# A change to a kernel

A Trainium2 kernel in Tile for eight cores. Each change is traced through the code before it is run; then its result is given, and at the end why.

## The inputs

From the reference program:

~~~python
D_MODEL = 2048
BATCH = 1
SEQ = 512
DEPTH = 1
GRID_W = 64
ROPE_THETA = 10000.0
Q_BLOCK = 128
EPS = 1e-6
HEAD_DIM = 128
HA = 8
HKV = 2
G_A = HA // HKV
HB = 8
QK_NOPE = 128
QK_ROPE = 64
V_DIM = 128
KV_RANK = 512
QK_B = QK_NOPE + QK_ROPE
W_QA = HA * HEAD_DIM
W_KA = HKV * HEAD_DIM
W_VA = HKV * HEAD_DIM
W_QB = HB * QK_B
W_CKV = KV_RANK
W_KPE = QK_ROPE
W_IN = W_QA + W_KA + W_VA + W_QB + W_CKV + W_KPE
MIX_A = HA * HEAD_DIM
MIX_B = HB * V_DIM
MIX_W = MIX_A + MIX_B
D_FF = 4 * D_MODEL
N_MOD = 6
kernel_name = "hybrid_gqa_mla_axialrope_block"
_drawn_inputs = setup_float32
def setup_float32(seed: int = 0) -> dict:
    key = jax.random.key(0)
    ks = jax.random.split(key, 20)
    f = jnp.float32
    def w(k, shape, fan_in):
        return jax.random.normal(k, shape, f) * (fan_in ** -0.5)
    def gain(k, shape):
        return 1.0 + 0.05 * jax.random.normal(k, shape, f)
    L = DEPTH
    return {
        "x": jax.random.normal(ks[0], (BATCH, SEQ, D_MODEL), f),
        "c": jax.random.normal(ks[1], (BATCH, D_MODEL), f),
        "w_ada": w(ks[2], (L, D_MODEL, N_MOD * D_MODEL), D_MODEL),
        "b_ada": 0.02 * jax.random.normal(ks[3], (L, N_MOD * D_MODEL), f),
        "g_pre_attn": gain(ks[4], (L, D_MODEL)),
        "w_in": w(ks[5], (L, D_MODEL, W_IN), D_MODEL),
        "g_q_a": gain(ks[6], (L, HEAD_DIM)),
        "g_k_a": gain(ks[7], (L, HEAD_DIM)),
        "g_ckv": gain(ks[8], (L, KV_RANK)),
        "w_kv_b": w(ks[9], (L, KV_RANK, HB * (QK_NOPE + V_DIM)), KV_RANK),
        "g_out_a": gain(ks[10], (L, MIX_A)),
        "g_out_b": gain(ks[11], (L, MIX_B)),
        "w_out": w(ks[12], (L, MIX_W, D_MODEL), MIX_W),
        "g_post_attn": gain(ks[13], (L, D_MODEL)),
        "g_pre_mlp": gain(ks[14], (L, D_MODEL)),
        "w_mlp_in": w(ks[15], (L, D_MODEL, D_FF), D_MODEL),
        "w_mlp_out": w(ks[16], (L, D_FF, D_MODEL), D_FF),
        "g_post_mlp": gain(ks[17], (L, D_MODEL)),
    }
def setup_float32(seed=0):
    import zlib
    import numpy as np
    out = dict(_drawn_inputs(seed))
    spreads = {}
    factors = {'g_pre_attn': 7.518,
     'g_q_a': 8.0,
     'g_k_a': 8.0,
     'g_ckv': 3.505,
     'g_out_a': 3.224,
     'g_out_b': 3.352}
    for name, (base, spread) in spreads.items():
        noise = np.random.default_rng([zlib.crc32(name.encode()), seed]).standard_normal(out[name].shape)
        drawn = base * np.exp(spread * noise) if base else spread * noise
        out[name] = __import__('jax').numpy.asarray(drawn.astype(out[name].dtype))
    for name, factor in factors.items():
        out[name] = (out[name] * factor).astype(out[name].dtype)
    return out
def setup_inputs():
    return {k: jnp.asarray(v).astype(jnp.bfloat16) for k, v in setup_float32(0).items()}
~~~

## The kernel

This version passes the check below.

~~~python
import numpy as np
import ml_dtypes
import concourse.bass as bass
from concourse import mybir
BF = mybir.dt.bfloat16
F32 = mybir.dt.float32
ALU = mybir.AluOpType
ACT = mybir.ActivationFunctionType
AX = mybir.AxisListType
RG = [list(range(8))]
ALL = ("core_a", "core_b", "hbm")
EPS = 1e-6
def input_shard_spec():
    return {
        "w_kv_b": (None, None, ALL),
        "w_mlp_in": (None, None, ALL),
        "w_mlp_out": (None, ALL, None),
    }
def _rope_np(dim):
    t = np.arange(512)
    row, col = (t // 64).astype(np.float32), (t % 64).astype(np.float32)
    half = dim // 2
    inv = np.float32(10000.0) ** (-np.arange(0, half, 2, dtype=np.float32) / np.float32(half))
    ar, ac = row[:, None] * inv, col[:, None] * inv
    ang = np.concatenate([ar, ar, ac, ac], axis=-1).astype(np.float32)
    def lay(a):
        return a.reshape(4, 128, dim).transpose(1, 0, 2).reshape(128, 4 * dim)
    return lay(np.cos(ang)).astype(np.float32), lay(np.sin(ang)).astype(np.float32)
def kernel(tc, ins, outs):
    nc = tc.nc
    V, S, G, T = nc.vector, nc.scalar, nc.gpsimd, nc.tensor
    out = outs[0]
    def gate(later, *earlier, sync=True):
        kind = mybir.DependencyClass.Sync if sync else mybir.DependencyClass.NoSync
        for e in earlier:
            tc.add_manual_dep(later.ins, e.ins.name, mybir.DependencyInfo(kind, mybir.DependencyReason.DATA), reason="pace")
    p = np.arange(128)
    ident = np.eye(128, dtype=np.float32)
    selY = np.zeros((128, 2, 32), np.float32)
    for t in range(2):
        for i in range(16):
            selY[np.arange(8) * 16 + i, t, t * 16 + i] = 1
    selX = np.zeros((8, 128, 2, 32), np.float32)
    for k in range(8):
        for t in range(2):
            for i in range(16):
                selX[k, 16 * k + i, t, 16 * t + i] = 1
    cb = np.concatenate([ident, selY.reshape(128, -1)], 1).astype(ml_dtypes.bfloat16)
    hh = (p[:, None] % 32 == p[None, :] % 32).astype(np.float32)
    cosA, sinA = _rope_np(128)
    cosB, sinB = _rope_np(64)
    cf = np.concatenate([np.full((128, 1), 1 / 16, np.float32), hh], 1).astype(np.float32)
    ctab = np.concatenate([cosA, sinA, cosB, sinB], 1).astype(np.float32)
    d_cb = nc.inline_tensor(cb, name="c_bf")
    d_cf = nc.inline_tensor(cf, name="c_f32")
    d_tab = nc.inline_tensor(ctab, name="c_tab")
    d_sx = nc.inline_tensor(selX.reshape(1024, 64).astype(ml_dtypes.bfloat16), name="c_selx")
    pid = nc.sync.partition_id()
    pidg = nc.gpsimd.partition_id()
    import contextlib
    es = contextlib.ExitStack()
    with es:
        sb = es.enter_context(tc.sbuf_pool(name="sb", bufs=1))
        ovp = es.enter_context(tc.sbuf_pool(name="ov", bufs=1))
        psp = es.enter_context(tc.psum_pool(name="ps", bufs=1))
        K = 1024
        def ov(shape, dt, name, kb):
            return ovp.tile(shape, dt, name=name, tag=name, offset=int(kb * K))
        def st(shape, dt=BF, name=None, tag=None, bufs=1):
            return sb.tile(shape, dt, name=name, tag=tag or name, bufs=bufs)
        def ps(name, shape, dt=F32, tag="acc"):
            return psp.tile(shape, dt, name=name, tag=tag, bufs={"acc": 4, "tp": 2, "sm": 2}[tag])
        def xchg(pairs, stream, **kw):
            with tc.collective(replica_groups=RG, shared_outs=[o[:] for o, _ in pairs], sems=len(pairs), stream=stream) as cc:
                incs = [cc.remote_dma_broadcast_einops(o[:], i, remote_sem=s, **kw) for (o, i), s in zip(pairs, cc.sems)]
                trig = list(cc.triggers)
                for (o, _), s, n in zip(pairs, cc.sems, incs):
                    cc.wait_inc(s, n, acquire=[o[:]])
            return trig
        nc.scalar.preload_act_table_set("natural_log_exp_and_others")
        ET = mybir.EngineType
        es.enter_context(tc.manual_schedule(engines={ET.PE, ET.Activation, ET.DVE, ET.Pool}))
        DS = nc.sync.dma_start
        ct = st([128, 16], BF, "ct")
        DS(out=ct[:], in_=ins["c"][0, :].rearrange("(p j) -> p j", j=16))
        consb = st([128, 192], BF, "consb")
        DS(out=consb[:, 0:128], in_=d_cb[:, 0:128])
        x = ov([128, 4, 2048], BF, "x", 0)
        xin = ins["x"][0].rearrange("(t p) d -> p t d", p=128)
        DS(out=x[:, 0, :], in_=xin[:, 0, :])
        consf = st([128, 129], F32, "consf")
        wa = ins["w_ada"][0].rearrange("(p j) n -> p j n", j=16)
        ada1 = [ov([128, 4, 512], BF, f"ada1_{k}", 64 + 4 * k) for k in range(4)]
        bsl = st([128, 6], BF, "bsl")
        ba = ins["b_ada"][0]
        for k in range(4):
            DS(out=ada1[k][:, :, 0:256], in_=wa[:, 4 * k:4 * k + 4, bass.ds(pid * 256, 256)])
            DS(out=ada1[k][:, :, 256:512], in_=wa[:, 4 * k:4 * k + 4, bass.ds(pid * 256 + 2048, 256)])
            if k == 0:
                DS(out=consf[:, 0:1], in_=d_cf[:, 0:1])
                DS(out=bsl[:, 0:2], in_=ba[bass.ds(pid * 256, 256)].rearrange("(j p) -> p j", p=128))
                DS(out=bsl[:, 2:4], in_=ba[bass.ds(pid * 256 + 2048, 256)].rearrange("(j p) -> p j", p=128))
                DS(out=bsl[:, 4:6], in_=ins["g_pre_attn"][0, bass.ds(pid * 256, 256)].rearrange("(j p) -> p j", p=128))
        for t in range(1, 4):
            DS(out=x[:, t, :], in_=xin[:, t, :])
        eps = st([128, 1], F32, "eps")
        V.memset(eps[:], EPS)
        ones = st([128, 128], BF, "ones")
        V.memset(ones[:], 1.0)
        identb = consb[:, 0:128]
        selYb = consb[:, 128:192].rearrange("p (t m) -> p t m", t=2)
        hhf = consf[:, 1:129]
        s16 = consf[:, 0:1]
        def rstd(o, ss, n, w):
            tmp = st([128, w], F32, "rstdtmp%d" % w, bufs=2)
            S.activation(tmp[:], ss, ACT.Ln, bias=eps[:, 0:1], scale=1.0 / n)
            S.activation(o, tmp[:], ACT.Exp, scale=-0.5)
        ca = st([128, 16], F32, "ca")
        ce = st([128, 16], F32, "ce")
        V.tensor_scalar(ce[:], ct[:], -1.0, 80.0, ALU.mult, ALU.min)
        S.activation(ce[:], ce[:], ACT.Exp)
        V.tensor_scalar(ce[:], ce[:], 1.0, None, ALU.add)
        V.reciprocal(ce[:], ce[:])
        V.tensor_tensor(ca[:], ce[:], ct[:], ALU.mult)
        chi = st([128, 16], BF, "chi")
        clo = st([128, 16], BF, "clo")
        V.tensor_copy(chi[:], ca[:])
        V.tensor_tensor(clo[:], ca[:], chi[:], ALU.subtract)
        crep = st([128, 16, 32], BF, "crep")
        V.tensor_copy(crep[:, :, 0:16], chi[:].unsqueeze(2).broadcast_to([128, 16, 16]))
        V.tensor_copy(crep[:, :, 16:32], clo[:].unsqueeze(2).broadcast_to([128, 16, 16]))
        def matvec(tiles, name):
            acc = ps("mv_" + name, [128, 512], tag="sm")
            for k in range(4):
                for q in range(4):
                    T.matmul(acc[32 * q:32 * q + 32, :], lhsT=crep[:, 4 * k + q, :], rhs=tiles[k][:, q, :],
                             start=(k == 0), stop=(k == 3))
            rows = ov([128, 512], F32, "mvrows" + name, 36 if name == "a" else 29)
            V.tensor_copy(rows[:], acc[:])
            return rows
        n_ev = [0]
        def evac(o, i, scale=None, e=None):
            n_ev[0] += 1
            if e == "S" or (e is None and n_ev[0] % 2):
                if scale is None:
                    return S.copy(o, i)
                return S.activation(o, i, ACT.Copy, scale=scale)
            if scale is None:
                return V.tensor_copy(o, i)
            return V.tensor_scalar(o, i, scale, None, ALU.mult)
        xT = ov([128, 16, 512], BF, "xT", 16)
        ssx = st([128, 4], F32, "ssx")
        rx = st([128, 4], F32, "rx")
        junkx = ov([128, 2048], BF, "junkx", 32)
        junk = st([128, 512], BF, "junk")
        def xsq(t):
            S.activation(junkx[:], x[:, t, :], ACT.Square, accum_out=ssx[:, t:t + 1])
        def xtr(t, gs, e):
            for g in gs:
                tp = ps("xtp", [128, 4, 128], BF, tag="acc")
                for c in range(4):
                    T.transpose(tp[:, c, :], x[:, t, (4 * g + c) * 128:(4 * g + c + 1) * 128], identb)
                evac(xT[:, 4 * g:4 * g + 4, 128 * t:128 * t + 128], tp[:], e=e[g % len(e)])
        xsq(0)
        xtr(0, range(4), "V")
        rows = matvec(ada1, "a")
        mps = ps("mps", [128, 4], tag="sm")
        for k in range(4):
            mpsw = T.matmul(mps[:, k:k + 1], lhsT=rows[:, 128 * k:128 * k + 128], rhs=s16, start=True, stop=True)
        modp = st([128, 4], F32, "modp")
        V.tensor_tensor(modp[:], mps[:], bsl[:, 0:4], ALU.add)
        modw = V.scalar_tensor_tensor(modp[:, 2:4], modp[:, 2:4], 1.0, bsl[:, 4:6], ALU.add, ALU.mult)
        modall = st([128, 8, 4], F32, "modall")
        xchg([(modall, modp[:])], None, repeat="R p f -> S p R f")
        xsq(1)
        xtr(1, range(4), "SV")
        xtr(2, range(4), "SV")
        xtr(3, range(4), "SV")
        shbf = st([128, 16], BF, "shbf")
        V.tensor_copy(shbf[:].rearrange("p (r j) -> p r j", j=2), modall[:, :, 0:2])
        shrep = [shbf[:, c:c + 1].broadcast_to([128, 128]) for c in range(16)]
        W = ov([128, 16, 520], BF, "W", 96)
        wi = ins["w_in"][0].rearrange("(c p) n -> p c n", p=128)
        for k in range(2):
            cs = slice(8 * k, 8 * k + 8)
            for d in (DS(out=W[:, cs, 0:64], in_=wi[:, cs, bass.ds(pid * 64 + 1024, 64)]),
                      DS(out=W[:, cs, 64:128], in_=wi[:, cs, bass.ds(pid * 64 + 3072, 64)]),
                      DS(out=W[:, cs, 128:136], in_=wi[:, cs, bass.ds(pid * 8 + 3584, 8)])):
                gate(d, mpsw)
        gqk = st([128, 2, 128], BF, "gqk")
        DS(out=gqk[:, 0, :], in_=ins["g_q_a"][0, :].partition_broadcast(128))
        DS(out=gqk[:, 1, :], in_=ins["g_k_a"][0, :].partition_broadcast(128))
        selX_ = st([128, 2, 32], BF, "selX")
        DS(out=selX_[:].rearrange("p a b -> p (a b)"), in_=d_sx[bass.ds(pid * 128, 128), :])
        tab = ov([128, 1536], F32, "tab", 112.5)
        DS(out=tab[:], in_=d_tab[:, :])
        DS(out=W[:, :, 136:264], in_=wi[:, :, bass.ds(pid * 128, 128)])
        DS(out=W[:, :, 264:520], in_=wi[:, :, bass.ds(pid * 192 + 1536, 256)])
        gcol = st([128, 2], BF, "gcol")
        DS(out=gcol[:, 0:1], in_=ins["g_out_a"][0, bass.ds(pid * 128, 128)].unsqueeze(1))
        DS(out=gcol[:, 1:2], in_=ins["g_out_b"][0, bass.ds(pid * 128, 128)].unsqueeze(1))
        gckv = st([128, 4], BF, "gckv")
        DS(out=gckv[:], in_=ins["g_ckv"][0].rearrange("(j p) -> p j", p=128))
        gcolf = st([128, 2], F32, "gcolf")
        gckvf = st([128, 4], F32, "gckvf")
        for c in range(16):
            evac(xT[:, c, :], xT[:, c, :], modall[:, c // 2, 2 + c % 2:3 + c % 2], e="V")
        xsq(2)
        xsq(3)
        rstd(rx[:], ssx[:], 2048, 4)
        t_cA = tab[:, 0:512].rearrange("p (t d) -> p t d", t=4)
        t_sA = tab[:, 512:1024].rearrange("p (t d) -> p t d", t=4)
        t_cB = tab[:, 1024:1280].rearrange("p (t d) -> p t d", t=4)
        t_sB = tab[:, 1280:1536].rearrange("p (t d) -> p t d", t=4)
        gtab = [ov([128, 4, 128], F32, f"gtab{k}", 118.5 + 2 * k) for k in range(4)]
        for k in range(2):
            gb = gqk[:, k, :].unsqueeze(1).broadcast_to([128, 4, 128])
            V.tensor_tensor(gtab[2 * k][:], t_cA, gb, ALU.mult)
            V.tensor_tensor(gtab[2 * k + 1][:], t_sA, gb, ALU.mult)
        psS = [ps(f"psS{t}", [128, 136]) for t in range(4)]
        bps = ps("bps", [128, 136], tag="sm")
        for c in range(16):
            T.matmul(bps[:], lhsT=shrep[c], rhs=W[:, c, 0:136], start=(c == 0), stop=(c == 15))
            for t in range(4):
                T.matmul(psS[t][:], lhsT=xT[:, c, 128 * t:128 * t + 128], rhs=W[:, c, 0:136], start=(c == 0), stop=(c == 15))
        bias = st([128, 456], F32, "bias")
        S.copy(bias[:, 0:136], bps[:])
        kvs = st([128, 4, 136], BF, "kvs")
        for t in range(4):
            kvw = V.scalar_tensor_tensor(kvs[:, t, :], psS[t][:], rx[:, t:t + 1], bias[:, 0:136], ALU.mult, ALU.add)
        kvg = ov([128, 8, 4, 136], BF, "kvg", 134.5)
        kvtrig = xchg([(kvg, kvs[:])], None, repeat="R p t f -> S p R t f")
        def proj(c0, c1, nm, tag):
            bp = ps("b" + nm, [128, c1 - c0], tag="sm")
            for c in range(16):
                T.matmul(bp[:], lhsT=shrep[c], rhs=W[:, c, c0:c1], start=(c == 0), stop=(c == 15))
            S.copy(bias[:, c0:c1], bp[:])
            def run(t):
                acc = ps("p" + nm, [128, c1 - c0], tag=tag)
                for c in range(16):
                    T.matmul(acc[:], lhsT=xT[:, c, 128 * t:128 * t + 128], rhs=W[:, c, c0:c1], start=(c == 0), stop=(c == 15))
                return acc
            return run
        big = []
        def bulk(first=None, **kw):
            d = DS(**kw)
            if first is not None:
                gate(d, first)
            if len(big) >= 3:
                gate(d, big[-3])
            big.append(d)
            return d
        wkv = st([128, 4, 256], BF, "wkv")
        bulk(first=kvtrig[0], out=wkv[:], in_=ins["w_kv_b"][0].rearrange("(c p) n -> p c n", p=128))
        wo = ov([128, 2, 2048], BF, "wo", 126.5)
        for h in range(2):
            bulk(first=kvtrig[0], out=wo[:, h, :], in_=ins["w_out"][0, bass.ds(pid * 128 + 1024 * h, 128), :])
        ada2 = []
        for gcp in range(2):
            tiles = [ov([128, 4, 512], BF, f"ada2_{gcp}_{k}", 64 + 16 * gcp + 4 * k) for k in range(4)]
            for k in range(4):
                for mm in range(2):
                    off = 2048 * (2 + 2 * gcp + mm)
                    bulk(out=tiles[k][:, :, 256 * mm:256 * mm + 256], in_=wa[:, 4 * k:4 * k + 4, bass.ds(pid * 256 + off, 256)])
            ada2.append(tiles)
        bcol = st([128, 4, 2], BF, "bcol")
        gcol3 = st([128, 3, 2], BF, "gcol3")
        for k, m in enumerate((2, 3, 4, 5)):
            gate(DS(out=bcol[:, k, :], in_=ba[bass.ds(pid * 256 + 2048 * m, 256)].rearrange("(j p) -> p j", p=128)), big[-4])
        for k, nm in enumerate(("g_post_attn", "g_pre_mlp", "g_post_mlp")):
            gate(DS(out=gcol3[:, k, :], in_=ins[nm][0, bass.ds(pid * 256, 256)].rearrange("(j p) -> p j", p=128)), big[-4])
        gate(DS(out=consb[:, 128:192], in_=d_cb[:, 128:192]), big[-4])
        gate(DS(out=consf[:, 1:129], in_=d_cf[:, 1:129]), big[-4])
        W1 = [ov([128, 8, 1024], BF, "W1a", 32), ov([128, 8, 1024], BF, "W1b", 48)]
        w1in = ins["w_mlp_in"][0].rearrange("(c p) n -> p c n", p=128)
        for c in range(8):
            bulk(out=W1[c // 4][:, 2 * (c % 4):2 * (c % 4) + 2, :], in_=w1in[:, 2 * c:2 * c + 2, :])
        def rope(o, src, ctab_, stab_, D, E, nm, rs=None):
            a = st([128, 4, D], F32, "ropeA%d" % D, bufs=1)
            b = st([128, 4, D], F32, "ropeB%d" % D, bufs=1)
            if rs is None:
                E.tensor_tensor(a[:], src, ctab_, ALU.mult)
                E.tensor_tensor(b[:], src, stab_, ALU.mult)
            else:
                for t in range(4):
                    E.scalar_tensor_tensor(a[:, t, :], src[:, t, :], rs[:, t:t + 1], ctab_[:, t, :], ALU.mult, ALU.mult)
                    E.scalar_tensor_tensor(b[:, t, :], src[:, t, :], rs[:, t:t + 1], stab_[:, t, :], ALU.mult, ALU.mult)
            f = D // 4
            av = a[:].rearrange("p t (h w f) -> p (t h) w f", w=2, f=f)
            bv = b[:].rearrange("p t (h w f) -> p (t h) w f", w=2, f=f)
            oview = o.rearrange("p t (h w f) -> p (t h) w f", w=2, f=f)
            E.tensor_tensor(oview[:, :, 0, :], av[:, :, 0, :], bv[:, :, 1, :], ALU.subtract)
            E.tensor_tensor(oview[:, :, 1, :], av[:, :, 1, :], bv[:, :, 0, :], ALU.add)
        def tpose4(dst, src, D, e):
            tp = ps("tp4", [128, 512], BF, tag="tp")
            for t in range(4):
                T.transpose(tp[0:D, 128 * t:128 * t + 128], src(t), identb)
            evac(dst, tp[0:D, :], e=e)
        qaf = ov([128, 4, 128], F32, "qaf", 144)
        qproj = proj(136, 264, "qa", "acc")
        for t in range(4):
            acc = qproj(t)
            V.scalar_tensor_tensor(qaf[:, t, :], acc[:], rx[:, t:t + 1], bias[:, 136:264], ALU.mult, ALU.add)
        xown = st([128, 2, 512], BF, "xown")
        def xownf(hf, e):
            gp = ps("xo", [128, 512], tag="sm")
            for t in range(2):
                for q in range(4):
                    T.matmul(gp[32 * q:32 * q + 32, :], lhsT=selX_[:, t, :], rhs=x[:, 2 * hf + t, 512 * q:512 * q + 512], start=(t == 0), stop=(t == 1))
            evac(xown[:, hf, :], gp[:], e=e)
        ssq = st([128, 4], F32, "ssq")
        rq = st([128, 4], F32, "rq")
        for t in range(4):
            S.activation(junk[:, 0:128], qaf[:, t, :], ACT.Square, accum_out=ssq[:, t:t + 1])
        rstd(rq[:], ssq[:], 128, 4)
        scA = st([128, 4], F32, "scA")
        nscA = st([128, 4], F32, "nscA")
        S.activation(scA[:], rq[:], ACT.Copy, scale=128 ** -0.5)
        S.activation(nscA[:], rq[:], ACT.Copy, scale=-(128 ** -0.5))
        qar = st([128, 4, 128], BF, "qar")
        rope(qar[:], qaf[:], gtab[0][:], gtab[1][:], 128, V, "qa")
        qn = st([128, 4, 128], BF, "qn")
        qpf = ov([128, 4, 64], F32, "qpf", 146)
        qprojb = proj(264, 456, "qb", "sm")
        def qbp(t):
            acc = qprojb(t)
            V.scalar_tensor_tensor(qn[:, t, :], acc[:, 0:128], rx[:, t:t + 1], bias[:, 264:392], ALU.mult, ALU.add)
            V.scalar_tensor_tensor(qpf[:, t, :], acc[:, 128:192], rx[:, t:t + 1], bias[:, 392:456], ALU.mult, ALU.add)
        qbp(0)
        ckT = ov([128, 4, 512], BF, "ckT", 151)
        def ckt(c, e):
            tp = ps("tpc", [128, 512], BF, tag="tp")
            for t in range(4):
                for o in range(2):
                    T.transpose(tp[64 * o:64 * o + 64, 128 * t:128 * t + 128], kvg[:, 2 * c + o, t, 64:128], identb)
            evac(ckT[:, c, :], tp[:], gckvf[:, c:c + 1], e=e)
        ssc = st([128, 4], F32, "ssc")
        rc = st([128, 4], F32, "rc")
        def sscf(t):
            S.activation(junk[:, 0:512].rearrange("p (r c) -> p r c", r=8), kvg[:, :, t, 64:128], ACT.Square, accum_out=ssc[:, t:t + 1])
        grp = (pidg // 4) * 2
        kaf = ov([128, 4, 128], F32, "kaf", 149)
        va = st([128, 4, 128], BF, "va")
        kpf = st([128, 4, 64], F32, "kpf")
        G.tensor_copy(kaf[:].rearrange("p t (r c) -> p r t c", r=2), kvg[:, bass.ds(grp, 2), :, 0:64])
        G.tensor_copy(kpf[:].rearrange("p t (r c) -> p r t c", r=8), kvg[:, :, :, 128:136])
        G.tensor_copy(va[:].rearrange("p t (r c) -> p r t c", r=2), kvg[:, bass.ds(grp + 4, 2), :, 0:64])
        G.tensor_copy(gckvf[:], gckv[:])
        kpr = st([128, 4, 64], BF, "kpr")
        rope(kpr[:], kpf[:], t_cB, t_sB, 64, G, "kp")
        ssk = st([128, 4], F32, "ssk")
        rk = st([128, 4], F32, "rk")
        for t in range(4):
            S.activation(junk[:, 0:128], kaf[:, t, :], ACT.Square, accum_out=ssk[:, t:t + 1])
        rstd(rk[:], ssk[:], 128, 4)
        kar = st([128, 4, 128], BF, "kar")
        ckt(0, "V")
        sscf(0)
        ckt(1, "S")
        qbp(1)
        rope(kar[:], kaf[:], gtab[2][:], gtab[3][:], 128, V, "ka", rk)
        sscf(1)
        sscf(2)
        ckt(2, "V")
        ckt(3, "S")
        sscf(3)
        rstd(rc[:], ssc[:], 512, 4)
        qaT = st([128, 512], BF, "qaT")
        kaT = st([128, 512], BF, "kaT")
        tpose4(qaT[:], lambda t: qar[:, t, :], 128, "V")
        xownf(0, "S")
        xownf(1, "S")
        tpose4(kaT[:], lambda t: kar[:, t, :], 128, "V")
        G.tensor_copy(gcolf[:], gcol[:])
        kvb = st([128, 4, 256], BF, "kvb")
        def kvmm(t, e):
            acc = ps("kvps", [128, 256], tag="sm")
            for c in range(4):
                T.matmul(acc[:], lhsT=ckT[:, c, 128 * t:128 * t + 128], rhs=wkv[:, c, :], start=(c == 0), stop=(c == 3))
            evac(kvb[:, t, :], acc[:], rc[:, t:t + 1], e=e)
        kpT = st([64, 512], BF, "kpT")
        knT = st([128, 512], BF, "knT")
        qnT = st([128, 512], BF, "qnT")
        qpT = st([64, 512], BF, "qpT")
        qpr = st([128, 4, 64], BF, "qpr")
        grows = ov([128, 4, 512], BF, "grows", 96)
        msend = st([128, 4, 2], F32, "msend")
        mgat = st([128, 8, 4, 2], F32, "mgat")
        mgb = st([128, 8, 4, 2], BF, "mgb")
        def gates_col(gcp, rows):
            mp = ps("mp", [128, 4], tag="tp")
            for k in range(4):
                T.matmul(mp[:, k:k + 1], lhsT=rows[:, 128 * k:128 * k + 128], rhs=s16, start=True, stop=True)
            V.tensor_tensor(msend[:, 2 * gcp:2 * gcp + 2, :].rearrange("p a b -> p (a b)"), mp[:], bcol[:, 2 * gcp:2 * gcp + 2, :].rearrange("p a b -> p (a b)"), ALU.add)
        def gates_send():
            V.tensor_tensor(msend[:, 0, :], msend[:, 0, :], gcol3[:, 0, :], ALU.mult)
            V.scalar_tensor_tensor(msend[:, 2, :], msend[:, 2, :], 1.0, gcol3[:, 1, :], ALU.add, ALU.mult)
            V.tensor_tensor(msend[:, 3, :], msend[:, 3, :], gcol3[:, 2, :], ALU.mult)
            xchg([(mgat, msend[:])], None, repeat="R p a b -> S p R a b")
        def gates_bc(m):
            if m == 0:
                V.tensor_copy(mgb[:], mgat[:])
            gp = ps("gp", [128, 512], tag="sm")
            for j in range(4):
                for q in range(4):
                    T.matmul(gp[32 * q:32 * q + 32, 128 * j:128 * j + 128], lhsT=mgb[:, 2 * q + j // 2, m, j % 2:j % 2 + 1].broadcast_to([128, 32]),
                             rhs=identb, start=True, stop=True)
            evac(grows[:, m, :], gp[:])
        scB = 192 ** -0.5
        rls = st([128, 2, 4], F32, "rls")
        Ps, PTs, oTs, zrs = {}, {}, {}, {}
        def score(u):
            h, t = u // 4, u % 4
            qs = slice(128 * t, 128 * t + 128)
            s_ps = ps("s_ps", [128, 512])
            if h == 0:
                T.matmul(s_ps[:], lhsT=qaT[:, qs], rhs=kaT[:], start=True, stop=True)
            else:
                T.matmul(s_ps[:], lhsT=qnT[:, qs], rhs=knT[:], start=True, stop=False)
                T.matmul(s_ps[:], lhsT=qpT[:, qs], rhs=kpT[:], start=False, stop=True)
            mx = st([128, 1], F32, "mx", bufs=4)
            V.reduce_max(mx[:], s_ps[:], axis=AX.X)
            nm = st([128, 1], F32, "nm", bufs=4)
            V.tensor_scalar(nm[:], mx[:], nscA[:, t:t + 1] if h == 0 else -scB, None, ALU.mult)
            P = st([128, 512], BF, "P", bufs=4)
            ls = st([128, 1], F32, "ls", bufs=8)
            S.activation(P[:], s_ps[:], ACT.Exp, bias=nm[:, 0:1], scale=scA[:, t:t + 1] if h == 0 else scB, accum_out=ls[:, 0:1])
            Ps[u] = (P, ls)
        def trans(u, e):
            h, t = u // 4, u % 4
            P, ls = Ps[u]
            if t % 2 == 0:
                PTs[u // 2] = st([128, 4, 256], BF, "PT", bufs=2)
            tp = ps("tpp", [128, 4, 128], BF, tag="tp")
            for c in range(4):
                T.transpose(tp[:, c, :], P[:, 128 * c:128 * c + 128], identb)
            evac(PTs[u // 2][:, :, 128 * (t % 2):128 * (t % 2) + 128], tp[:], e=e)
            V.reciprocal(rls[:, h, t:t + 1], ls[:])
        def pv(g):
            h = g // 2
            o_ps = ps("o_ps", [128, 256], tag="sm")
            for c in range(4):
                T.matmul(o_ps[:], lhsT=va[:, c, :] if h == 0 else kvb[:, c, 128:256], rhs=PTs[g][:, c, :], start=(c == 0), stop=(c == 3))
            oT = st([128, 256], BF, "oT", bufs=3)
            sq = st([128, 256], BF, "sq", bufs=3)
            V.tensor_scalar(oT[:], o_ps[:], gcolf[:, h:h + 1], None, ALU.mult)
            S.activation(sq[:], o_ps[:], ACT.Square)
            zs = [ov([128, 2050], BF, f"zs{g}{tt}", (0, 0, 8.125, 80.5)[g] + 4.0625 * tt) for tt in range(2)]
            oTs[g] = (oT, sq, zs)
        def zproj(g, tt, tag="acc"):
            h = g // 2
            oT, sq, zs = oTs[g]
            t = 2 * (g % 2) + tt
            r = rls[:, h, t:t + 1]
            sp = ps("ssp", [128, 1], tag="tp")
            T.matmul(sp[:], lhsT=sq[:, 128 * tt:128 * tt + 128], rhs=ones[:, 0:1], start=True, stop=True)
            V.tensor_scalar(zs[tt][:, 2048:2049], sp[:], r, r, ALU.mult, ALU.mult)
            V.tensor_copy(zs[tt][:, 2049:2050], ones[:, 0:1])
            for n in range(4):
                acc = ps("zacc", [128, 512], tag=tag)
                T.matmul(acc[:], lhsT=oT[:, 128 * tt:128 * tt + 128], rhs=wo[:, h, 512 * n:512 * n + 512], start=True, stop=True)
                evac(zs[tt][:, 512 * n:512 * n + 512], acc[:], r)
        ZR = [[16.25, 20.375, 24.5, 104], [64, 68.125, 72.25, 76.375]]
        def zsend(hf):
            pairs = []
            for h in range(2):
                zs = oTs[2 * h + hf][2]
                zr = [ov([128, 2050], BF, f"zr{h}{hf}{tt}", ZR[hf][2 * h + tt]) for tt in range(2)]
                pairs += [(zr[tt], zs[tt][:]) for tt in range(2)]
                zrs[2 * h + hf] = zr
            xchg(pairs, "z", rearrange="R (S i) c -> S (R i) c")
        def row_ss(src):
            ss = st([128, 1], F32, "rr", bufs=2)
            S.activation(junk[:], src, ACT.Square, accum_out=ss[:])
            hp = ps("hp", [128, 1], tag="tp")
            T.matmul(hp[:], lhsT=hhf, rhs=ss[:], start=True, stop=True)
            return hp
        def rstdb(o, ss, b):
            tmp = st([128, 1], F32, "rstdtmp1", bufs=2)
            S.activation(tmp[:], ss, ACT.Ln, bias=b[:, 0:1], scale=1.0 / 2048)
            S.activation(o, tmp[:], ACT.Exp, scale=-0.5)
        x1s, h2g = {}, {}
        htrig = []
        def post(hf):
            ssz = ps("ssz", [128, 2], tag="tp")
            psz = []
            for h in range(2):
                zr = zrs[2 * h + hf]
                pz = ps(f"pz{h}", [128, 512], tag="sm")
                for tt in range(2):
                    for q in range(4):
                        T.matmul(pz[32 * q:32 * q + 32, :], lhsT=selYb[:, tt, :], rhs=zr[tt][:, 512 * q:512 * q + 512], start=(tt == 0), stop=(tt == 1))
                for tt in range(2):
                    for q in range(4):
                        T.matmul(ssz[32 * q:32 * q + 32, h:h + 1], lhsT=selYb[:, tt, :], rhs=zr[tt][:, 2048:2049], start=(tt == 0), stop=(tt == 1))
                psz.append(pz)
            za = ov([128, 512], F32, f"za{hf}", 89 + 2 * hf)
            S.copy(za[:], psz[0][:])
            lab = st([128, 2], F32, "lab", bufs=2)
            S.activation(lab[:], ssz[:], ACT.Ln, bias=eps[:, 0:1], scale=1.0 / 1024)
            ebias = st([128, 1], F32, "ebias", bufs=2)
            V.tensor_scalar(ebias[:], ssz[:, 1:2], EPS / 1024, EPS * EPS, ALU.mult, ALU.add)
            rat = st([128, 1], F32, "rat", bufs=2)
            V.tensor_tensor(rat[:], lab[:, 1:2], lab[:, 0:1], ALU.subtract)
            S.activation(rat[:], rat[:], ACT.Exp, scale=0.5)
            zt = ov([128, 512], F32, f"zt{hf}", 155)
            V.scalar_tensor_tensor(zt[:], za[:], rat[:, 0:1], psz[1][:], ALU.mult, ALU.add)
            yield
            rz = st([128, 1], F32, "rz", bufs=2)
            hp = row_ss(zt[:])
            V.tensor_tensor(zt[:], zt[:], grows[:, 0, :], ALU.mult)
            rstdb(rz[:], hp[:], ebias)
            x1 = ov([128, 512], F32, f"x1_{hf}", 151 + 2 * hf)
            V.scalar_tensor_tensor(x1[:], zt[:], rz[:, 0:1], xown[:, hf, :], ALU.mult, ALU.add)
            x1s[hf] = x1
            yield
            r2 = st([128, 1], F32, "r2", bufs=2)
            hp = row_ss(x1[:])
            V.tensor_tensor(zt[:], x1[:], grows[:, 2, :], ALU.mult)
            rstdb(r2[:], hp[:], eps)
            h2 = st([128, 512], BF, "h2", bufs=1)
            V.scalar_tensor_tensor(h2[:], zt[:], r2[:, 0:1], grows[:, 1, :], ALU.mult, ALU.add)
            yield
            tp = ps("h2tp", [128, 4, 128], BF, tag="tp")
            for j in range(4):
                T.transpose(tp[:, j, :], h2[:, 128 * j:128 * j + 128], identb)
            hs = st([128, 4, 128], BF, "h2s", bufs=2)
            S.copy(hs[:, 0:2, :], tp[:, 0:2, :])
            V.tensor_copy(hs[:, 2:4, :], tp[:, 2:4, :])
            hg = ov([128, 8, 4, 128], BF, f"h2g{hf}", (112.5, 134.5)[hf])
            htrig.extend(xchg([(hg, hs[:])], "h", repeat="R p j f -> S p R j f"))
            h2g[hf] = hg
        uT = ov([128, 8, 512], BF, "uT", 142.5)
        def mlp1(hf, m):
            acc = ps("uacc", [128, 256])
            for q in range(4):
                for j in range(4):
                    kc = 4 * q + j
                    T.matmul(acc[:].rearrange("p (r f) -> p r f", r=8), lhsT=W1[kc // 8][:, kc % 8, 128 * m:128 * m + 128],
                             rhs=h2g[hf][:, :, j, 32 * q:32 * q + 32], start=(kc == 0), stop=(kc == 15))
            ur = st([128, 256], BF, "ur", bufs=2)
            S.activation(ur[:].rearrange("p (t r i) -> p r t i", t=2, r=8), acc[:].rearrange("p (r t i) -> p r t i", r=8, t=2), ACT.Relu)
            V.tensor_tensor(uT[:, m, 256 * hf:256 * hf + 256], ur[:], ur[:], ALU.mult)
        yrs, ypss = {}, {}
        def mlp2(hf, n):
            ys = ov([128, 2, 512], BF, f"ys{hf}{n}", 64 + 2 * n + 8 * hf)
            yr = ov([128, 2, 512], BF, f"yr{hf}{n}", 80 + 2 * n + 8 * hf)
            for tt in range(2):
                t = 2 * hf + tt
                acc = ps("yacc", [128, 512])
                for m in range(8):
                    T.matmul(acc[:], lhsT=uT[:, m, 128 * t:128 * t + 128], rhs=W2[m // 4][:, m % 4, 512 * n:512 * n + 512], start=(m == 0), stop=(m == 7))
                evac(ys[:, tt, :], acc[:])
            xchg([(yr, ys[:])], "y", rearrange="R (S i) t c -> S (R i) t c")
            yrs[hf, n] = yr
        def ysum(hf, n):
            if hf not in ypss:
                ypss[hf] = ps(f"Y{hf}", [128, 512], tag="sm")
            for tt in range(2):
                T.matmul(ypss[hf][32 * n:32 * n + 32, :], lhsT=selYb[:, tt, :], rhs=yrs[hf, n][:, tt, :], start=(tt == 0), stop=(tt == 1))
        def final(hf, yps):
            ry = st([128, 1], F32, "ry", bufs=2)
            hp = row_ss(yps[:])
            of = ov([128, 512], F32, f"of{hf}", 104 + 2 * hf)
            V.tensor_tensor(of[:], yps[:], grows[:, 3, :], ALU.mult)
            rstdb(ry[:], hp[:], eps)
            ob = ov([128, 512], BF, f"ob{hf}", 108 + hf)
            V.scalar_tensor_tensor(ob[:], of[:], ry[:, 0:1], x1s[hf][:], ALU.mult, ALU.add)
            og = ov([128, 8, 512], BF, f"og{hf}", (112.5, 134.5)[hf])
            xchg([(og, ob[:])], "o", repeat="R p f -> S p R f")
            for q in range(4):
                for tt in range(2):
                    r0 = 256 * hf + 128 * tt
                    eng = (nc.sync, nc.scalar)[tt] if hf else nc.sync
                    eng.dma_start(out=out[0, r0:r0 + 128, 512 * q:512 * q + 512].rearrange("(r i) c -> i r c", i=16),
                                  in_=og[32 * q + 16 * tt:32 * q + 16 * tt + 16, :, :])
        for u in range(4):
            score(u)
        kvmm(0, "V")
        kvmm(1, "S")
        qbp(2)
        kvmm(2, "V")
        kvmm(3, "S")
        trans(0, "V")
        qbp(3)
        rope(qpr[:], qpf[:], t_cB, t_sB, 64, G, "qp")
        trans(1, "S")
        tpose4(kpT[:], lambda t: kpr[:, t, :], 64, "V")
        tpose4(knT[:], lambda t: kvb[:, t, 0:128], 128, "S")
        pv(0)
        trans(2, "V")
        tpose4(qnT[:], lambda t: qn[:, t, :], 128, "S")
        rows0 = matvec(ada2[0], "b0")
        trans(3, "S")
        tpose4(qpT[:], lambda t: qpr[:, t, :], 64, "V")
        score(4)
        score(5)
        score(6)
        score(7)
        pv(1)
        rows1 = matvec(ada2[1], "b1")
        gates_col(0, rows0)
        trans(4, "S")
        gates_col(1, rows1)
        gates_send()
        trans(5, "V")
        pv(2)
        zproj(0, 0)
        trans(6, "S")
        zproj(0, 1)
        trans(7, "V")
        zproj(2, 0)
        zproj(2, 1)
        zsend(0)
        pv(3)
        gates_bc(0)
        zproj(1, 0)
        gates_bc(1)
        gates_bc(2)
        zproj(1, 1)
        p0, p1 = post(0), post(1)
        for _ in range(4):
            next(p0, None)
        zproj(3, 0)
        zproj(3, 1)
        zsend(1)
        W2 = [ov([128, 4, 2048], BF, f"W2_{k}", 16 * k) for k in range(2)]
        w2in = ins["w_mlp_out"][0].rearrange("(c p) n -> p c n", p=128)
        for k in range(2):
            for m in range(4):
                bulk(first=htrig[0] if k == 0 and m < 3 else None, out=W2[k][:, m, :], in_=w2in[:, 4 * k + m, :])
        gates_bc(3)
        for m in range(8):
            mlp1(0, m)
            if 2 <= m <= 5:
                next(p1, None)
        for m in range(8):
            mlp1(1, m)
        mlp2(0, 0)
        mlp2(0, 1)
        for n in range(2, 4):
            mlp2(0, n)
            ysum(0, n - 2)
        mlp2(1, 0)
        ysum(0, 2)
        mlp2(1, 1)
        ysum(0, 3)
        final(0, ypss[0])
        for n in range(2, 4):
            mlp2(1, n)
            ysum(1, n - 2)
        ysum(1, 2)
        ysum(1, 3)
        final(1, ypss[1])
~~~

## The check

Each version is built for the chip and then run in the instruction-level simulator with its race detector on. The run must end, and the outputs must be finite and agree with the reference within bounds. A version can fail by a data race, a semaphore race, a deadlock, NaN or inf, wrong values, a read of memory that it has not written, or a refusal by the build. The simulator fills memory that was never written with NaN and refuses most reads of bytes that still belong to an earlier tile. Tile gives a tile its slot at its first write; tiles of one tag take their slots in the order in which the code first writes them, while other ready work may be reordered; a deadlock over slots is found when the kernel is built. The race detector takes semaphore waits and drains, with what follows from them, as order. Queue order serves between TensorE's matmuls and transposes, except in the row-tile case below; on another engine it does not order a compute instruction's write after an earlier compute instruction's read, whatever the distance. It also counts as data races, when nothing orders them, two engines on one PSUM bank and 32-partition quadrant, reads included; two matmuls from different row tiles of one tiling mode into one bank and quadrant; and two Pool instructions in which different Q7 cores both read or both write the same 16 partitions, the cores being counted from each operand's start partition. A wait on an engine's compute instruction covers its earlier compute instructions. Most reads of SBUF or PSUM bytes last written under another tensor's name are refused, padding included.

## Change 1, to the kernel above

~~~diff
--- before.py
+++ after.py
@@ -126,6 +126,9 @@
         clo = st([128, 16], BF, "clo")
         V.tensor_copy(chi[:], ca[:])
         V.tensor_tensor(clo[:], ca[:], chi[:], ALU.subtract)
+        chl = st([128, 16, 2], BF, "chl")
+        V.tensor_copy(chl[:, :, 0], chi[:])
+        V.tensor_copy(chl[:, :, 1], clo[:])
         crep = st([128, 16, 32], BF, "crep")
         V.tensor_copy(crep[:, :, 0:16], chi[:].unsqueeze(2).broadcast_to([128, 16, 16]))
         V.tensor_copy(crep[:, :, 16:32], clo[:].unsqueeze(2).broadcast_to([128, 16, 16]))
@@ -135,7 +138,7 @@
                 for q in range(4):
                     T.matmul(acc[32 * q:32 * q + 32, :], lhsT=crep[:, 4 * k + q, :], rhs=tiles[k][:, q, :],
                              start=(k == 0), stop=(k == 3))
-            rows = ov([128, 512], F32, "mvrows" + name, 36 if name == "a" else 29)
+            rows = ov([128, 512], F32, "mvrows" + name, {"b0": 29, "b1": 113}[name])
             V.tensor_copy(rows[:], acc[:])
             return rows
         n_ev = [0]
@@ -163,12 +166,15 @@
                 evac(xT[:, 4 * g:4 * g + 4, 128 * t:128 * t + 128], tp[:], e=e[g % len(e)])
         xsq(0)
         xtr(0, range(4), "V")
-        rows = matvec(ada1, "a")
-        mps = ps("mps", [128, 4], tag="sm")
+        mps = ps("mps", [128, 4, 2], tag="sm")
         for k in range(4):
-            mpsw = T.matmul(mps[:, k:k + 1], lhsT=rows[:, 128 * k:128 * k + 128], rhs=s16, start=True, stop=True)
+            for q in range(4):
+                for b in range(4):
+                    mpsw = T.matmul(mps[:, b, :], lhsT=ada1[k][:, q, 128 * b:128 * b + 128], rhs=chl[:, 4 * k + q, :],
+                                    start=(k + q + b == 0), stop=(k + q + b == 9))
         modp = st([128, 4], F32, "modp")
-        V.tensor_tensor(modp[:], mps[:], bsl[:, 0:4], ALU.add)
+        V.tensor_tensor(modp[:], mps[:, :, 0], bsl[:, 0:4], ALU.add)
+        V.tensor_tensor(modp[:], modp[:], mps[:, :, 1], ALU.add)
         modw = V.scalar_tensor_tensor(modp[:, 2:4], modp[:, 2:4], 1.0, bsl[:, 4:6], ALU.add, ALU.mult)
         modall = st([128, 8, 4], F32, "modall")
         xchg([(modall, modp[:])], None, repeat="R p f -> S p R f")
@@ -354,27 +360,24 @@
             S.activation(junk[:, 0:128], kaf[:, t, :], ACT.Square, accum_out=ssk[:, t:t + 1])
         rstd(rk[:], ssk[:], 128, 4)
         kar = st([128, 4, 128], BF, "kar")
-        ckt(0, "V")
+        ckt(0, "S")
         sscf(0)
+        rope(kar[:], kaf[:], gtab[2][:], gtab[3][:], 128, V, "ka", rk)
         ckt(1, "S")
-        qbp(1)
-        rope(kar[:], kaf[:], gtab[2][:], gtab[3][:], 128, V, "ka", rk)
-        sscf(1)
-        sscf(2)
-        ckt(2, "V")
-        ckt(3, "S")
-        sscf(3)
-        rstd(rc[:], ssc[:], 512, 4)
         qaT = st([128, 512], BF, "qaT")
         kaT = st([128, 512], BF, "kaT")
         tpose4(qaT[:], lambda t: qar[:, t, :], 128, "V")
-        xownf(0, "S")
-        xownf(1, "S")
+        qbp(1)
+        sscf(1)
+        sscf(2)
+        ckt(2, "S")
         tpose4(kaT[:], lambda t: kar[:, t, :], 128, "V")
+        sscf(3)
+        rstd(rc[:], ssc[:], 512, 4)
         G.tensor_copy(gcolf[:], gcol[:])
         kvb = st([128, 4, 256], BF, "kvb")
         def kvmm(t, e):
-            acc = ps("kvps", [128, 256], tag="sm")
+            acc = ps("kvps", [128, 256], tag=("sm", "tp")[t % 2])
             for c in range(4):
                 T.matmul(acc[:], lhsT=ckT[:, c, 128 * t:128 * t + 128], rhs=wkv[:, c, :], start=(c == 0), stop=(c == 3))
             evac(kvb[:, t, :], acc[:], rc[:, t:t + 1], e=e)
@@ -550,74 +553,87 @@
                 acc = ps("yacc", [128, 512])
                 for m in range(8):
                     T.matmul(acc[:], lhsT=uT[:, m, 128 * t:128 * t + 128], rhs=W2[m // 4][:, m % 4, 512 * n:512 * n + 512], start=(m == 0), stop=(m == 7))
-                evac(ys[:, tt, :], acc[:])
+                if hf == 1 and n == 3:
+                    S.copy(ys[:, tt, 0:256], acc[:, 0:256])
+                    V.tensor_copy(ys[:, tt, 256:512], acc[:, 256:512])
+                else:
+                    evac(ys[:, tt, :], acc[:])
             xchg([(yr, ys[:])], "y", rearrange="R (S i) t c -> S (R i) t c")
             yrs[hf, n] = yr
-        def ysum(hf, n):
+        def ysum(hf, ns):
             if hf not in ypss:
                 ypss[hf] = ps(f"Y{hf}", [128, 512], tag="sm")
             for tt in range(2):
-                T.matmul(ypss[hf][32 * n:32 * n + 32, :], lhsT=selYb[:, tt, :], rhs=yrs[hf, n][:, tt, :], start=(tt == 0), stop=(tt == 1))
+                for n in ns:
+                    T.matmul(ypss[hf][32 * n:32 * n + 32, :], lhsT=selYb[:, tt, :], rhs=yrs[hf, n][:, tt, :], start=(tt == 0), stop=(tt == 1))
         def final(hf, yps):
             ry = st([128, 1], F32, "ry", bufs=2)
             hp = row_ss(yps[:])
             of = ov([128, 512], F32, f"of{hf}", 104 + 2 * hf)
             V.tensor_tensor(of[:], yps[:], grows[:, 3, :], ALU.mult)
             rstdb(ry[:], hp[:], eps)
-            ob = ov([128, 512], BF, f"ob{hf}", 108 + hf)
-            V.scalar_tensor_tensor(ob[:], of[:], ry[:, 0:1], x1s[hf][:], ALU.mult, ALU.add)
-            og = ov([128, 8, 512], BF, f"og{hf}", (112.5, 134.5)[hf])
-            xchg([(og, ob[:])], "o", repeat="R p f -> S p R f")
-            for q in range(4):
-                for tt in range(2):
-                    r0 = 256 * hf + 128 * tt
-                    eng = (nc.sync, nc.scalar)[tt] if hf else nc.sync
-                    eng.dma_start(out=out[0, r0:r0 + 128, 512 * q:512 * q + 512].rearrange("(r i) c -> i r c", i=16),
-                                  in_=og[32 * q + 16 * tt:32 * q + 16 * tt + 16, :, :])
+            r0 = 256 * hf
+            pairs = []
+            for e in range(2):
+                sl = slice(256 * e, 256 * e + 256)
+                ob = ov([128, 256], BF, f"ob{hf}{e}", 108 + hf + 0.5 * e)
+                V.scalar_tensor_tensor(ob[:], of[:, sl], ry[:, 0:1], x1s[hf][:, sl], ALU.mult, ALU.add)
+                og = ov([128, 8, 256], BF, f"og{hf}{e}", (112.5, 134.5)[hf] + 4 * e)
+                pairs.append((og, ob[:]))
+            xchg(pairs, "o", repeat="R p f -> S p R f")
+            for e in range(2):
+                for q in range(4):
+                    for tt in range(2):
+                        r0 = 256 * hf + 128 * tt
+                        eng = (nc.sync, nc.scalar)[tt] if hf else nc.sync
+                        eng.dma_start(out=out[0, r0:r0 + 128, 512 * q + 256 * e:512 * q + 256 * e + 256].rearrange("(r i) c -> i r c", i=16),
+                                      in_=pairs[e][0][32 * q + 16 * tt:32 * q + 16 * tt + 16, :, :])
         for u in range(4):
             score(u)
+        ckt(3, "V")
+        xownf(0, "S")
+        qbp(2)
         kvmm(0, "V")
         kvmm(1, "S")
-        qbp(2)
         kvmm(2, "V")
         kvmm(3, "S")
-        trans(0, "V")
         qbp(3)
         rope(qpr[:], qpf[:], t_cB, t_sB, 64, G, "qp")
+        trans(0, "V")
+        xownf(1, "S")
         trans(1, "S")
         tpose4(kpT[:], lambda t: kpr[:, t, :], 64, "V")
         tpose4(knT[:], lambda t: kvb[:, t, 0:128], 128, "S")
-        pv(0)
         trans(2, "V")
         tpose4(qnT[:], lambda t: qn[:, t, :], 128, "S")
-        rows0 = matvec(ada2[0], "b0")
+        pv(0)
         trans(3, "S")
         tpose4(qpT[:], lambda t: qpr[:, t, :], 64, "V")
         score(4)
         score(5)
         score(6)
         score(7)
+        rows0 = matvec(ada2[0], "b0")
         pv(1)
+        zproj(0, 0, "sm")
+        trans(4, "S")
+        trans(5, "V")
+        zproj(0, 1)
+        pv(2)
         rows1 = matvec(ada2[1], "b1")
+        trans(6, "S")
+        zproj(2, 0)
+        trans(7, "V")
+        zproj(2, 1)
+        zsend(0)
         gates_col(0, rows0)
-        trans(4, "S")
         gates_col(1, rows1)
         gates_send()
-        trans(5, "V")
-        pv(2)
-        zproj(0, 0)
-        trans(6, "S")
-        zproj(0, 1)
-        trans(7, "V")
-        zproj(2, 0)
-        zproj(2, 1)
-        zsend(0)
         pv(3)
-        gates_bc(0)
         zproj(1, 0)
-        gates_bc(1)
-        gates_bc(2)
         zproj(1, 1)
+        for m in range(3):
+            gates_bc(m)
         p0, p1 = post(0), post(1)
         for _ in range(4):
             next(p0, None)
@@ -626,29 +642,26 @@
         zsend(1)
         W2 = [ov([128, 4, 2048], BF, f"W2_{k}", 16 * k) for k in range(2)]
         w2in = ins["w_mlp_out"][0].rearrange("(c p) n -> p c n", p=128)
-        for k in range(2):
+        def w2load(k):
             for m in range(4):
-                bulk(first=htrig[0] if k == 0 and m < 3 else None, out=W2[k][:, m, :], in_=w2in[:, 4 * k + m, :])
+                bulk(first=htrig[k] if m < 3 else None, out=W2[k][:, m, :], in_=w2in[:, 4 * k + m, :])
+        w2load(0)
         gates_bc(3)
         for m in range(8):
             mlp1(0, m)
             if 2 <= m <= 5:
                 next(p1, None)
+        w2load(1)
         for m in range(8):
             mlp1(1, m)
-        mlp2(0, 0)
-        mlp2(0, 1)
-        for n in range(2, 4):
+        for n in range(4):
             mlp2(0, n)
-            ysum(0, n - 2)
         mlp2(1, 0)
-        ysum(0, 2)
+        ysum(0, range(4))
         mlp2(1, 1)
-        ysum(0, 3)
         final(0, ypss[0])
-        for n in range(2, 4):
-            mlp2(1, n)
-            ysum(1, n - 2)
-        ysum(1, 2)
-        ysum(1, 3)
+        mlp2(1, 2)
+        mlp2(1, 3)
+        ysum(1, range(3))
+        ysum(1, [3])
         final(1, ypss[1])
~~~

### Trace

**1. Hunks in order.**
- New `chl` [128,16,2] bf16, written from `chi` and `clo`.
- `matvec` offsets: "b0" stays at 29 KiB, "b1" moves to 113, "a" goes.
- The first modulation product writes `mps` [128,4,2] directly; `modp` takes two adds.
- `ckt`, `qbp`, `xownf`, `sscf` and `tpose4` are reordered, and `kvps` alternates tags sm/tp.
- `mlp2(1,3)` splits its evacuation between ScalarE and VectorE.
- `ysum` takes a list of n. `final` sends two halves `ob`/`og`.
- The attention tail is reordered, with one `zproj` on tag sm.
- `W2` loads become `w2load(0)` and `w2load(1)`, gated by `htrig[k]`.

**2. `chl` and `mps` operands.** `chl[:, :, 0]` and `chl[:, :, 1]` fill all 32 columns from `chi` and `clo`, both written just above. The matmul has lhsT `ada1[k][:, q, 128*b:...]` [128,128] and rhs [128,2], both bf16 in SBUF, with output [128,2] fp32 in PSUM. These are legal. Is the result the same? Formerly 16 copies of hi and 16 of lo per quadrant were summed with 1/16, giving hi plus lo over all k and q. Now column 0 is hi and column 1 is lo, and the two adds join them. Block b on partition p is channel 128b+p, as `bsl` is laid out.

**3. Accumulation flags.** `start=(k + q + b == 0)` is true once, at k=q=b=0. Are b=1..3 left accumulating on stale data? The Trainium skill's PSUM page says a starting matmul clears the written-bits of the whole 2 KiB bank over the quadrants written, and that a later matmul overwrites where the bit is clear. M is 128, so all four quadrants are cleared. At k=0,q=0,b=1, columns 2-3 have clear bits and are overwritten; b=2 and b=3 likewise. At q=1,b=0, bits are set and it adds. A middle trip, k=2,q=1,b=3, adds. The last, 3+3+3=9, carries stop; the other columns never get stop, but that page says stop has no observable effect. No other start enters this bank, since `mps` owns it. The single-start form is thus sound, provided the simulator accepts columns without stop.

**4. `modp`.** `V.tensor_tensor(modp[:], mps[:, :, 0], bsl...)` and the second add each have one PSUM input, which is allowed. `mpsw` is now the last of 64 matmuls; W at 96-112.25 KiB does not touch `ada1` at 64-80, so the gate remains only pacing.

**5. `mvrowsb1` at 113-115 KiB.** It lies inside `tab` (112.5-118.5). Who still reads `tab`? The last reader is `rope(qpr[:], qpf[:], t_cB, t_sB, 64, G, "qp")`, traced before `rows1`. The VectorE copy waits for the release from Pool; Pool waits only on `qbp(3)`'s VectorE writes, which are earlier in VectorE's order. No cycle. Afterwards `h2g0` at 112.5 needs `rows1` released: `gates_col(1, rows1)` precedes `post(0)`. `mvrowsb0` at 29-31 lies in `xT` (16-32), last read in `qbp(3)`, also earlier; the nearest `zr` ends at 24.5+4.004=28.5.

**6. Key/query reorder.** `ckt(0,"S")` scales by `gckvf`, written by Pool earlier. `rope(kar...)` follows `rstd(rk...)`. `qaT` and `kaT` are complete before `score(0)`. `rc` needs the four `sscf`, which read `kvg`, not `ckT`, so `ckt(3)` after the scores is harmless. `kvmm(0)` reads all four `ckT[:, c]`; `ckt(3,"V")` comes before it. `kvb` is complete before `knT` and `pv(2)`. `xownf(0)` and `xownf(1)` both precede the first `zs` write over `x`.

**7. PSUM slots.** `kvps` in tp takes one padded bank; tags remain 4+2+2=8 banks. Each `kvps` is freed by its own evacuation. For t=1 in tp, the predecessors are `ckt` tiles, evacuated with no later dependence. `zproj(0,0,"sm")` cycles two sm slots after `pv(1)`; its evacuations wait on `rls` (from `trans(0)`) and `x`'s release, both earlier.

**8. SBUF rotation in attention.** PT has 2 slots: PT0 by trans 0-1, PT1 by trans 2-3, then trans 4 needs `pv(0)` done, which precedes it; trans 6 needs `pv(1)`, also earlier. P has 4: score 4-7 need trans 0-3, all traced earlier. oT/sq have 3: `pv(3)` needs `zproj(0,0)` and `zproj(0,1)`, both earlier. zs1 at 0 needs zs0's send from `zsend(0)`, traced before `zproj(1,0)`. The zr destinations need `xT` and W released, both finished by `qbp(3)`. No core's readiness depends on a later instruction of its own.

**9. Gates.** `gates_send` follows both `gates_col`, and `gates_bc(0)` writes `mgb` before 1 and 2. `grows` 0-2 precede `post(0)`, which reads 0, 1, 2; row 3 is written before `final`.

**10. W2 loads.** `htrig[0]` exists after four `next(p0)`. For `w2load(1)`, `next(p1)` runs at m=2,3,4,5, and post has three yields, so the fourth reaches the exchange; `htrig[1]` exists. W2_1 at 16-32 needs zr00/zr01/zr10 (read by `post(0)`), zs2 (sent) and rows0 (read), all earlier. Its writes precede `mlp2`. The gates point only at earlier instructions.

**11. Split evacuation.** `S.copy(ys[:, tt, 0:256], acc[:, 0:256])` and `V.tensor_copy(... acc[:, 256:512])` read one bank from two engines. A collision? Both are accesses of one PSUM tile, and Tile serialises any same-bank pair of two engines within a tensor, reads included. The send reads both halves of `ys`.

**12. `ysum`.** For tt=0, starts at n=0..3 clear only quadrant n, since M=32 at partitions 32n. tt=1 then adds. K is 128, so there is one row tile; the column tiles differ and partitions are disjoint. `ysum(0, range(4))` follows all four `mlp2(0,n)`. `ysum(1, range(3))` plus `[3]` covers all quadrants before `row_ss` reads them.

**13. `final`.** `ob` takes 0.5 KiB each: 108, 108.5, 109, 109.5, clear of `of` (104-108). `og` is 8·256·2=4 KiB: 112.5, 116.5 and 134.5, 138.5, ending at 142.5 where `uT` begins. The h2g tiles beneath were last read in `mlp1`. `xchg` takes two pairs with two semaphores, as `zsend` does with four. Output columns 512q+256e cover 0-2047 once; rows are unchanged, and source and destination are both [16,8,256]. Both `og` are acquired inside `xchg` before the DMAs.

**14. Weighing.** No step ended in a fault. The riskiest new access is the single-start accumulation into `mps`, closed by the bank-wide clear at `start=(k + q + b == 0)`; next is `rows1` over `tab`, closed by the tile release after the Pool rope. Residual doubt lies with reordered waits across collectives, whose builder code is not printed. The forecast is a pass.

Verdict before the run: it passes the check (chance of passing: 83 in 100).

### Result

The version passed the check.

## Why change 1 passed

A near version deadlocked:

~~~text
concourse.bass_interp.DeadlockException: Deadlock detected!
Tile mvrowsb1_1154 (needed by I-1155, InstTensorCopy from kernel.py::142) is waiting for a slot of tag 'mvrowsb1' (without tag= or offset=, a tile's tag is its name) of pool 'ov' (bufs=1); live tiles on the bytes of that tag's free slots: mvrowsb0_1066.
Tile ssp_1187 (needed by I-1188, InstMatmult from kernel.py::459) is waiting for a slot of tag 'tp' of pool 'ps' (bufs=2); all of that tag's slots are held by ssp_1164, tpp_1180.
If the tiles on a line above must be live at the same time, raise bufs= for their tag or give some of them another tag.
[cut]
~~~

From that version to this one:

~~~diff
--- before.py
+++ after.py
@@ -139,5 +139,5 @@
                     T.matmul(acc[32 * q:32 * q + 32, :], lhsT=crep[:, 4 * k + q, :], rhs=tiles[k][:, q, :],
                              start=(k == 0), stop=(k == 3))
-            rows = ov([128, 512], F32, "mvrows" + name, 36 if name == "a" else 29)
+            rows = ov([128, 512], F32, "mvrows" + name, {"b0": 29, "b1": 113}[name])
             V.tensor_copy(rows[:], acc[:])
             return rows
@@ -172,5 +172,5 @@
                 for b in range(4):
                     mpsw = T.matmul(mps[:, b, :], lhsT=ada1[k][:, q, 128 * b:128 * b + 128], rhs=chl[:, 4 * k + q, :],
-                                    start=(k + q == 0), stop=(k == 3 and q == 3))
+                                    start=(k + q + b == 0), stop=(k + q + b == 9))
         modp = st([128, 4], F32, "modp")
         V.tensor_tensor(modp[:], mps[:, :, 0], bsl[:, 0:4], ALU.add)
~~~

The weakest place is the lifetime of `rows0`. After the change, `rows1 = matvec(ada2[1], "b1")` runs before `gates_col(0, rows0)`, with `zproj(2, 0)`, both remaining `trans` calls and `zproj(2, 1)` in between. `rows0` is therefore live while `rows1` is written. The line that keeps this right is `{"b0": 29, "b1": 113}[name]`, which gives the two tiles separate bytes.

The near version put both at 29. Its message says `mvrowsb1_1154` waits on bytes whose live tile is `mvrowsb0_1066`. The stuck copy I-1155 is `V.tensor_copy(rows[:], acc[:])`, and VectorE work traced after it stands behind it. `rows0` is freed only by the `gates_col(0, rows0)` matmuls, which follow `zproj(2, 1)` on TensorE. There `ssp_1187` waits for a tp slot, both held by `ssp_1164` and `tpp_1180`. By order, and by the numbers counted on from I-1155, these are the tiles of `zproj(2, 0)` and `trans(7, "V")`, both evacuated by VectorE after I-1155. The circle closes, and the build stops.

The other hunk of that diff touches no slot, so it plays no part in this deadlock. It mends a second fault that the stopped build never reached: with `start=(k + q == 0)` each block's start cleared the bits of the blocks before it in the bank, so by the rule in step 3 the first products of blocks 0 to 2 would have been overwritten at `q` = 1.

The kernel before the change also had both at 29, but `gates_col(0, rows0)` stood directly after `rows1 = matvec(...)`, so TensorE reached the releasing reads with no tp tile needing VectorE in between. The deciding rule, that a tile waits while another tile is live on its bytes, comes from the message.

On a chip. No chip run of this version is shown, and a pass in the simulator leaves that open.

The trace in hindsight. The forecast was right. Step 5 came nearest: it cleared 113-115 KiB of `tab` and 29-31 KiB of the `zr` tiles. It never asked whether `rows0` is still live when `rows1` is written, which is what the new offset answers.

Step 7 is false in "the predecessors are ckt tiles": before `kvmm(1, "S")` the last two tp tiles are the `tp4` of `tpose4(kaT[:], ...)` and the tile of `ckt(3,"V")`.

Step 8's "The zr destinations need `xT` and W released" holds only for `zsend(0)`: by `ZR[1]` the four tiles of `zsend(1)` lie at 64-80.4 KiB, over the `ada2` tiles, which the two `matvec` calls read earlier.

Step 3's doubt about columns without stop is settled for the simulator. Step 10's reading of `htrig[1]` as the second exchange's trigger rests on unprinted `cc.triggers`. Step 14's doubt over the reordered exchanges is settled for the simulator only.

To carry over. When a reorder moves a tile's last read past the first write of another tile on the same bytes, check the work now between them: if the releasing engine must first get a slot of a tag whose slots are all held, and only evacuations that stand behind the blocked write can free one, the build deadlocks; here different offsets prevent it.
